# Two transformer layers: retention, differential attention, memory attention and SwiGLU feed-forward

A Trainium2 kernel in Tile, and a series of changes to it. Each change is traced through the code, then its result is given.

The kernel keeps the activations of 512 tokens in eight `xT` tiles and runs two layers, each an attention block followed by a feed-forward block. The operands of most fp32 products are split into a high and a low part, and the product is computed as three TensorE matmuls (`mm3`) into PSUM banks, and most feed-forward columns use a seven-product block scheme on half-token operands from `token_halves`. Python generators on the `Weave` heap place the ScalarE, Vector, GpSimd and DMA work between the matmuls; the heap's times only decide the order in which instructions are written down. Tiles share slots by tag (`wk`, `qk`, `zo`, `v`, `qc`, `wr` and others), and `take`, `need` and `give` keep a count of the pages in use for some of the tags. Semaphores follow from the tracked reads and writes of the tiles.

## The inputs

The reference program's inputs, by name, type and shape:

~~~text
x: float32 [1, 512, 1024]
mem: float32 [1, 256, 1024]
attn_norm_w: float32 [2, 1024]
w_in: float32 [2, 1024, 2560]
w_out: float32 [2, 1024, 1024]
mem_norm_w: float32 [1024]
w_mem_kv: float32 [2, 1024, 512]
mem_q_norm_w: float32 [2, 64]
mem_k_norm_w: float32 [2, 64]
ret_gn_w: float32 [1, 6, 128]
diff_q_norm_w: float32 [1, 64]
diff_k_norm_w: float32 [1, 64]
diff_lambda_q1: float32 [1, 64]
diff_lambda_k1: float32 [1, 64]
diff_lambda_q2: float32 [1, 64]
diff_lambda_k2: float32 [1, 64]
diff_subln_w: float32 [1, 128]
ffn_norm_w: float32 [2, 1024]
w_gate_up: float32 [2, 1024, 5632]
w_down: float32 [2, 2816, 1024]
~~~

## The kernel

This version passes the check below. Parts that the changes do not touch are left out, as marked.

~~~python
import heapq
import math
from contextlib import ExitStack
import numpy as np
import concourse.bass as bass
import concourse.tile as tile
from concourse import mybir
from concourse._compat import with_exitstack
from concourse.masks import make_identity
F32 = mybir.dt.float32
F32R = mybir.dt.float32r
AF = mybir.ActivationFunctionType
ALU = mybir.AluOpType
AX = mybir.AxisListType
P = 128
D = 1024
T = 512
M = 256
KT = D // P
TT = T // P
DEPTH = 2
H = 6
HM = 4
DH = 64
MAIN = 768
FFN = 2816
NF = FFN // P
EPS = 1e-6
LAM_INIT = 0.8 - 0.6 * math.exp(-0.3)
HALF = (slice(0, 64), slice(64, 128))
SUBS = ((0, 5), (5, 11), (11, 16), (16, 22))
HT = T // 2
KH = KT // 2
CW = 1024
C_ATT, C_FFN, C_MEM = 0, 16, 32
C_MQ, C_MK, C_GN, C_DQ, C_DK, C_SUB, C_LAM = 40, 42, 44, 50, 51, 52, 53
NPAR = C_LAM + 4 * DH
def in_blocks(layer):
    r = lambda a, n: list(range(a, a + n))
    if layer == 0:
        out = [("v1", r(1280, 256) + r(2304, 256)), ("v0", r(768, 512))]
        for p in range(3):
            out += [(f"q{p}", r(p * P, P)), (f"k{p}", r(384 + p * P, P))]
        out += [(f"g{h}", r(1536 + h * P, P)) for h in range(H)]
    else:
        q0, q1, q2 = [(f"qk{p}", r(p * 256, 256) + r(768 + p * 256, 256)) for p in range(3)]
        v0, v1, qc = ("v0", r(1536, 512)), ("v1", r(2048, 256)), ("qc", r(2304, 256))
        out = [qc, v0, q0, q1, q2, v1]
    return out
KV_AT = (2, 0)
def chunk_specs():
    specs = []
    r = lambda a, n: list(range(a, a + n))
    for l in range(DEPTH):
        for j, (name, cols) in enumerate(in_blocks(l)):
            if j == KV_AT[l]:
                for i in range(4):
                    specs.append((("kv", l, i), "w_mem_kv", l, i * 256, 2, r(0, 512)))
            n = len(cols) // P
            for i in range(n):
                specs.append((("in", l, name, i), "w_in", l, i * (D // n), KT // n, cols))
        for d in range(KT):
            specs.append((("out", l, d), "w_out", l, 0, KT, r(d * P, P)))
        for s, (f0, f1) in enumerate(SUBS):
            for f in range(f0, f1):
                for u in range(2):
                    if s == 0:
                        specs.append((("gu", l, f, u), "w_gate_up", l, 0, KT, r(u * FFN + f * P, P)))
                    else:
                        both = r(f * P, P) + r(FFN + f * P, P)
                        specs.append((("st", l, f, u), "w_gate_up", l, u * KH * P, KH, both))
    for l in range(DEPTH):
        for s, (f0, f1) in enumerate(SUBS):
            for d in range(KT):
                for z, (a, b) in enumerate(pieces(s)):
                    specs.append((("down", l, s, d, z), "w_down", l, (f0 + a) * P, b - a, r(d * P, P)))
    return specs
def pieces(s):
    n = SUBS[s][1] - SUBS[s][0]
    return (0, 3), (3, n)
def gaps(s):
    n = 3 * (SUBS[s][1] - SUBS[s][0])
    skip = max(0, n - 2 * KT)
    places = [[] for _ in range(n + 1)]
    for i, z in enumerate((d, z) for d in range(KT) for z in range(2)):
        places[min(i + skip, n)].append(z)
    return places
SPECS = chunk_specs()
INDEX = {s[0]: i for i, s in enumerate(SPECS)}
RING = INDEX["down", 0, 0, 0, 0]
NOUT = 4
DELAY = {("pe", "act"): 0.20, ("pe", "dve"): 0.20, ("act", "pe"): 0.23, ("act", "dve"): 0.14,
         ("act", "pool"): 0.17, ("dve", "pe"): 0.20, ("dve", "act"): 0.13, ("dve", "pool"): 0.16,
         ("dve", "dve"): 0.12, ("pool", "pe"): 0.20, ("pool", "dve"): 0.06, ("pool", "act"): 0.08}
EARLY = 0.1
BACKLOG = 4.0
LATER = 4.0
TURNS = ("wr", "wh", "wl")
def region(ap):
    step = ap.ap[0][0]
    lo = ap.offset % step
    return ap.tensor.name, lo, lo + 1 + sum(s * (n - 1) for s, n in ap.ap[1:])
def free_size(ap):
    n = 1
    for d in ap.shape[1:]:
        n *= d
    return n
class Weave:
    def __init__(self):
        self.n, self.q = 0, []
        self.clock = {"pe": 0.0, "dve": 0.0, "act": 0.0, "pool": 0.0, "dma": 0.0}
        self.written = {}
        self.slots, self.slot, self.seen = {}, {}, {}
        self.port = {"dve": [], "pool": []}
        self.last = self.cur = self.now = 0.0
    @property
    def t(self):
        return self.clock["pe"]
    def ready(self, *aps):
        return max([end + DELAY.get((by, "pe"), 2.0) for ap in aps for _, _, end, by in self.written[region(ap)[0]]])
    def add(self, gen, delay=0.2):
        heapq.heappush(self.q, (max(self.now, self.t) + delay, self.n, gen))
        self.n += 1
    def page(self, tag, bufs, name):
        slots = self.slots.setdefault(tag, [[0.0, "pe"] for _ in range(bufs)])
        self.slot[name] = old = slots[0] if tag in TURNS else min(slots)
        slots.append(slots.pop(0))
        self.written[name] = [(0, 1 << 20, *old)]
    def run(self, engine, us, outs, ins, port=False):
        start = self.clock[engine]
        banks = [self.seen.setdefault(region(ap)[0], {}) for ap in ins + outs if ap.tensor.name.startswith("ps_")]
# ... lines 132 to 159 left out
    def backlog(self):
        return max(self.clock["dve"], self.clock["act"]) - max(self.now, self.t)
    def step(self):
        due, _, gen = heapq.heappop(self.q)
        self.now = max(self.now, self.t, due - EARLY)
        self.cur = 0.0
        try:
            delay = next(gen)
        except StopIteration:
            return
        due = max(self.now, self.cur) if delay is None else self.now + max(delay, EARLY + 0.1)
        heapq.heappush(self.q, (due, self.n, gen))
        self.n += 1
    def pump(self):
        self.now = self.t
        while self.q and self.q[0][0] <= self.t + EARLY:
            self.step()
    def until(self, cond):
        self.now = self.t
        for _ in range(100000):
            if cond():
                return
            self.step()
        raise RuntimeError("the side streams wait for each other")
class Engine:
    def __init__(self, weave, name, engine):
        self.weave, self.name, self.engine = weave, name, engine
    def __getattr__(self, op):
        call = getattr(self.engine, op)
        def go(out, *args, **kw):
# ... lines 190 to 199 left out
            elif self.name == "pool":
                us = 0.3 + 0.165 * n if kw.get("op") == ALU.pow else 0.17 + 0.0021 * n
            elif self.name == "dma":
                us = n * P * 4 / 360e3
            else:
                us = 0.07 + 0.00104 * n + 0.06 * any(free_size(v) == 1 and n > 1 for v in ins[1:])
            if self.name == "dma":
                self.weave.clock["dma"] = max(self.weave.clock["dma"], self.weave.t, self.weave.now)
            wide = [v for v in ins if free_size(v) > 1 or n == 1]
            here = [not v.tensor.name.startswith("ps_") for v in wide]
            double = sum(here) > 1 or op == "tensor_scalar" and all(here)
            port = self.name == "pool" or self.name == "dve" and double
            self.weave.run(self.name, us, outs, ins, port)
            return call(out, *args, **kw)
        return go
@with_exitstack
def body(ctx: ExitStack, tc: tile.TileContext, x_d, mem_d, w_d, par_d, dec_d, ali_d, out_d):
    nc = tc.nc
    const = ctx.enter_context(tc.tile_pool(name="const", bufs=1))
    sb = ctx.enter_context(tc.tile_pool(name="sb", bufs=1))
    ps = ctx.enter_context(tc.tile_pool(name="ps", bufs=1, space=bass.MemoryType.PSUM))
    W = Weave()
    V, A, G = Engine(W, "dve", nc.vector), Engine(W, "act", nc.scalar), Engine(W, "pool", nc.gpsimd)
    TE, DMA = Engine(W, "pe", nc.tensor), Engine(W, "dma", nc.sync)
    uid = [0]
    def nm(s):
        uid[0] += 1
        return f"{s}_{uid[0]}"
    def page(tag, shape, bufs, dt=F32):
        z = sb.tile(shape, dt, tag=tag, name=nm(tag), bufs=bufs)
        W.page(tag, bufs, region(z[:, 0:1])[0])
        return z
    CAP = {"wk": 13, "qk": 16, "zo": 6, "tab": 3, "ps": 8, "acc": 6, "o": 2}
    free = dict(CAP)
    banks = [0.0] * CAP["ps"]
    def need(tag, n, also=None):
        W.until(lambda: free[tag] >= n and (also is None or free[also] >= n))
        for z in (tag, also) if also else (tag,):
            free[z] -= n
    def take(**tags):
        n = tags.get("ps", 0)
        while True:
            if any(free[tag] < n_ for tag, n_ in tags.items()):
                yield 0.3
                continue
            due = max(heapq.nsmallest(n, banks), default=0.0) + 0.2
            if not n or due <= max(W.now, W.t) + EARLY:
                break
            W.cur = due
            yield
        for tag, n in tags.items():
            free[tag] -= n
    def give(tag, n):
        free[tag] += n
        if tag == "ps":
            for _ in range(n):
                heapq.heappush(banks, W.last)
    def wk(shape, dt=F32):
        return page("wk", shape, CAP["wk"], dt)
    def qk(shape, dt=F32R):
        return page("qk", shape, CAP["qk"], dt)
    def zo(shape, dt=F32):
        return page("zo", shape, CAP["zo"], dt)
    def tab(shape):
        return page("tab", shape, 3)
    def small(n):
        return page("sm", [P, n], 32)
    def bank():
        b = ps.tile([P, 512], F32, tag="ps", name=nm("ps"), bufs=CAP["ps"])
        W.written[region(b[:, :])[0]] = [(0, 512, heapq.heappop(banks), "dve")]
        return b
    def acc():
        need("ps", 1, "acc")
        return bank()
    def f(ap):
        return ap.bitcast(F32)
    ident = const.tile([P, P], F32, name="ident")
    make_identity(nc, ident)
    ones_r = const.tile([P, P], F32R, name="ones")
    ones = f(ones_r)
    nc.vector.memset(ones, 1.0)
    mhalf = const.tile([P, 16], F32, name="mhalf")
    nc.vector.memset(mhalf, -0.5)
    mv = const.tile([P, 2, HM, 2, DH], F32R, name="mv")
    mkY = [const.tile([P, 2, M], F32R, name=f"mkY{c}") for c in range(2)]
    mkL = [const.tile([P, 2, M], F32R, name=f"mkL{c}") for c in range(2)]
    xT = [const.tile([P, T], F32, name=f"xT{k}") for k in range(KT)]
    par = const.tile([P, NPAR], F32, name="par")
    der = const.tile([P, 8], F32, name="der")
    def col(c):
        return par[:, c:c + 1]
    class Store(dict):
        def at(self, k):
            W.until(lambda: k in self)
            return self[k]
    def mm3(out, a, b, start, stop, weave=False, resume=False):
        (aH, aL), (bH, bL) = a, b
        for i, (l_, r_) in enumerate(((aH, bH), (aH, bL), (aL, bH))):
            TE.matmul(out, lhsT=l_, rhs=r_, start=start and i == 0, stop=stop and i == 2, skip_group_check=resume)
            if weave:
                W.pump()
    def mm3_pair(pair):
        for i, (l, r) in enumerate(((0, 0), (0, 1), (1, 0))):
            for out, a, b in pair:
                TE.matmul(out, lhsT=a[l], rhs=b[r], start=i == 0, stop=i == 2)
    def mm_stacked(outs, x, y, yl, xs, ys):
        for c, out in enumerate(outs):
            TE.matmul(out, lhsT=xs(x[c]), rhs=ys(y[c]), start=True, stop=False)
        for c, out in enumerate(outs):
            TE.matmul(out, lhsT=xs(x[c]), rhs=ys(yl[c]), start=False, stop=True)
    def transpose(out, src):
        TE.transpose(out, src, ident)
    def split_h(dH, src, scale=None):
        if scale is None:
            A.activation(dH, src, AF.Copy)
        else:
            A.activation(dH, src, AF.Copy, scale=scale)
    def split_l(dH, dL, src, scale=None):
        if scale is None:
            V.tensor_tensor(dL, src, f(dH), op=ALU.subtract)
        else:
            V.scalar_tensor_tensor(dL, src, scale, f(dH), op0=ALU.mult, op1=ALU.subtract)
    def split(*parts):
        for dH, _, *src in parts:
            split_h(dH, *src)
        yield
        for p in parts:
            split_l(*p)
    def stack(x, src, scale=None):
        rows = [(h, src[h]) if scale is None else (h, src[h], scale[h]) for h in HALF]
        for c, (h, *z) in enumerate(rows):
            split_h(x[c][h], *z)
        yield
        for c, (h, *z) in enumerate(rows):
            split_l(x[c][h], x[c][HALF[1 - c]], *z)
    def twice(y, yl, src, scale=None):
        rows = [(h, src[h]) if scale is None else (h, src[h], scale[h]) for h in HALF]
        for c, (h, *z) in enumerate(rows):
            for o in HALF:
                split_h(y[c][o], *z)
        yield
        for c, (h, *z) in enumerate(rows):
            for o in HALF:
                split_l(y[c][h], yl[c][o], *z)
    def power(dst, src, n):
        G.tensor_tensor(dst, src, mhalf[:, :n], op=ALU.pow)
    loaded, staged = {}, Store()
    def load_chunk(i):
        if i in loaded or i >= RING:
            return
        n = SPECS[i][4] * len(SPECS[i][5])
        raw = page("wr", [P, CW], 3)
        parts = 2 if i < 4 else 1
        cuts = [slice(j * n // parts, (j + 1) * n // parts) for j in range(parts)]
        for s in cuts:
            DMA.dma_start(raw[:, s], w_d[i][:, s])
            if i == 0:
                DMA.dma_start(xT[cuts.index(s)], x_d[cuts.index(s)])
        loaded[i] = raw, cuts, n
    begun, left = set(), set()
    def begin(i):
        if i not in begun and i < RING and SPECS[i][0][0] != "st":
            begun.add(i)
            if i < 3:
                load_chunk(i)
            W.add(split_chunk(i))
    def split_chunk(i):
# ... lines 367 to 392 left out
        load_chunk(i + 3)
    def chunk(*key, ahead=2):
        i = INDEX[key]
        for j in range(ahead + 1 if i > 2 else 2):
            begin(i + j)
        return staged.at(i)
    def xw_page():
        return page("xw", [P, T], 2 * KT, F32R)
    class Norm:
        pass
    def token_norm(srcs, ntok, out, bc=False, sq_sum=None, after=lambda: None):
        n = ntok // P
        if sq_sum is None:
# ... lines 406 to 456 left out
    class NormX:
        def __init__(self, c, bc=False, later=0.0):
            self.c, self.bc, self.xw, self.nrm, self.sums, self.later = c, bc, Store(), Norm(), 0, later
        def add(self, k):
            W.add(self.tile(k))
        def tile(self, k):
            W.cur = W.ready(xT[k])
            yield
            h_, l_ = xw_page(), xw_page()
            yield from split((h_, l_, xT[k], col(self.c + k)))
            self.xw[k] = h_, l_
            while k > 0 and self.sums == 0:
                yield 0.3
            if self.later:
                yield self.later
            yield from take(tab=1)
            sq = tab([P, T])
            A.activation(sq, xT[k], AF.Square)
            if k == 0:
                self.sq_sum = sq
            else:
                yield
                G.tensor_tensor(self.sq_sum, self.sq_sum, sq, op=ALU.add)
                give("tab", 1)
            self.sums += 1
            if self.sums == KT:
                W.add(token_norm(None, T, self.nrm, self.bc, self.sq_sum), 0.0)
    def tok_block(layer, name, xw, evac, first=False):
        accs = []
        for i in range(4):
            wH, wL = chunk("in", layer, name, i)
            order = [(t, kk) for t in range(TT) for kk in range(2)]
            for t, kk in sorted(order, key=lambda z: z[1]) if first and i < 3 else order:
                if i == 0 and kk == 0:
                    accs.append(acc())
                k, ts = 2 * i + kk, slice(t * P, (t + 1) * P)
                xH, xL = xw.at(k)
                mm3(accs[t], (xH[:, ts], xL[:, ts]), (wH[kk], wL[kk]), k == 0, k == KT - 1, True)
                if k == KT - 1:
                    W.add(evac(t, accs[t]))
    def tok_block_half(layer, name, xw, evac):
        ws = [chunk("in", layer, name, i, ahead=2 - i) for i in range(2)]
        for t in range(TT):
            a = acc()
            ts = slice(t * P, (t + 1) * P)
            for k in range(KT):
                w = ws[k // 4]
                xH, xL = xw.at(k)
                mm3(a[:, :256], (xH[:, ts], xL[:, ts]), (w[0][k % 4], w[1][k % 4]), k == 0, k == KT - 1, True)
            W.add(evac(t, a[:, :256]))
    def feat_tile(a, w, acts, first=True, last=True, cols=slice(0, T)):
        for i, (k, store, key) in enumerate(acts):
            act = [z[:, cols] for z in store.at(key)]
            mm3(a[:, cols], (w[0][k], w[1][k]), act, first and i == 0, last and i == len(acts) - 1, True)
    def every(store, n):
        return [(k, store, k) for k in range(n)]
    def group_norm(src, em, groups, dst):
        by = lambda z: z.rearrange("p (g d) -> p g d", d=DH)
        ms, mt, q = small(groups), small(groups), small(groups)
        V.tensor_reduce(ms, by(dst), axis=AX.X, op=ALU.add)
        V.tensor_scalar(mt, ms, 1.0 / DH, em, op0=ALU.mult, op1=ALU.add)
        yield
        power(q, mt, groups)
        yield
        V.tensor_tensor(by(dst), by(src), q.unsqueeze(2).to_broadcast([P, groups, DH]), op=ALU.mult)
    def head_norm(z, po, em):
        A.activation(z, po.rearrange("p (t e) -> p t e", t=TT), AF.Square)
        yield
        ms, mt, q = small(TT), small(TT), small(TT)
        V.tensor_reduce(ms, z, axis=AX.X, op=ALU.add)
        V.scalar_tensor_tensor(mt, ms, 1.0 / P, em, op0=ALU.mult, op1=ALU.add)
        yield
        power(q, mt, TT)
        yield
        V.tensor_tensor(z, po.rearrange("p (t e) -> p t e", t=TT), q.unsqueeze(2).to_broadcast([P, TT, P]), op=ALU.mult)
    def mem_load(layer):
        if layer == 0:
            free["qk"] -= 8
            hs, ls = [[qk([P, 2, M]) for _ in range(4)] for _ in range(2)]
        else:
            hs, ls = [[page("v", [P, 3, M], 8, F32R) for _ in range(3)] for _ in range(2)]
        raws = [zo([P, 2, M]) for _ in range(4)]
        free["zo"] -= 4
        n = 2 if layer == 0 else 3
        wm = Store()
        srcs = [raws[k // 2][:, k % 2, :] for k in range(KT)]
        flat = [z.rearrange("p a m -> p (a m)") for z in raws]
        def prepare(kp):
            W.cur = W.ready(flat[kp])
            yield
            ks = (2 * kp, 2 * kp + 1)
            parts = [(hs[k // n][:, k % n, :], ls[k // n][:, k % n, :]) for k in ks]
            yield from split(*((*p, srcs[k], col(C_MEM + k)) for p, k in zip(parts, ks)))
            wm.update(zip(ks, parts))
# ... lines 551 to 554 left out
    def mem_kv(layer, mem, mem_norm):
# ... lines 556 to 568 left out
        W.add(mem_side(layer, accs, flat, mem_norm))
    def mem_side(layer, accs, flat, nrm):
        parts = []
        for m in range(2):
# ... lines 573 to 621 left out
    def qc_pages():
        return page("qc", [P, 2, T], 2, F32R), page("qc", [P, 2, T], 2, F32R), []
# ... lines 624 to 707 left out
    def transpose_head(z):
        tb = bank()
        for t in range(TT):
            transpose(tb[:, t * P:(t + 1) * P], z[:, t, :])
        return tb
    def retention_layer(layer, first, mem_norm):
        xw, nrm = first.xw, first.nrm
        vt = [(page("v", [P, MAIN], 8, F32R), page("v", [P, MAIN], 8, F32R)) for _ in range(TT)]
# ... lines 716 to 718 left out
        def evac_v1(t, a):
            yield from take(wk=1)
            qn = wk([P, 256])
            vH, vL = vt[t][0][:, 512:], vt[t][1][:, 512:]
            split_h(vH, a[:, :256])
            A.activation(qn, a[:, 256:512], AF.Square)
            yield
            split_l(vH, vL, a[:, :256])
            vready.add((1, t))
            yield from qc_evac(layer, t, a[:, 256:512], nrm, qcs, qn)
        def evac_v0(t, a):
            yield from split((vt[t][0][:, :512], vt[t][1][:, :512], a))
            vready.add((0, t))
            give("ps", 1)
            give("acc", 1)
# ... lines 734 to 743 left out
        def evac_qk(name, a, res):
            n = 4 if name[0] == "q" else 2
            while free["qk"] < n + 5:
                yield 0.3
            yield from take(qk=n)
            pairs.add(name)
            z = [qk([P, T]) for _ in range(n)]
            yield from twice(z[:2], z[2:], a) if n == 4 else stack(z, a)
            give("ps", 1)
            give("acc", 1)
            res[name[0]] = z
        def qk_proj(p):
            res = {}
            for c in "qk":
                a = acc()
                feat_tile(a, chunk("in", layer, f"{c}{p}", 0), every(xw, KT))
                W.add(evac_qk(f"{c}{p}", a, res))
            return res
# ... lines 762 to 840 left out
        def out_pages():
            while free["qk"] < (2 if started[0] == H else 7 if "k2" in pairs else 13):
                yield 0.5
            yield from take(qk=2)
        def lane(p, res):
            while len(res) < 2:
                yield 0.5
            for h in (2 * p, 2 * p + 1):
                while started[0] < h or W.backlog() > BACKLOG:
                    yield 0.5
                W.add(attend(h, res))
                yield 1.0
# ... lines 853 to 872 left out
        return oT, om
    def diff_layer(layer, xw, nrm, mem_norm):
        lam, subw, dqn = der[:, 2:3], der[:, 3:4], der[:, 4:5]
        vt = [(page("v", [P, MAIN], 8, F32R), page("v", [P, MAIN], 8, F32R)) for _ in range(TT)]
        qcs = qc_pages()
        oT, om, vready = Store(), Store(), [set(), set()]
        def evac_v(i, t, a):
            while not hasattr(nrm, "r"):
                yield 0.5
            cols = slice(0, 512) if i == 0 else slice(512, MAIN)
            yield from split((vt[t][0][:, cols], vt[t][1][:, cols], a, nrm.r[:, t:t + 1]))
            give("ps", 1)
            give("acc", 1)
            vready[i].add(t)
        def evac_qk(res, t, a, ready):
            while not hasattr(nrm, "r"):
                yield 0.5
# ... lines 890 to 913 left out
        def qk_proj(p):
            res, ready = [], []
            tok_block(layer, f"qk{p}", xw, lambda t, a: evac_qk(res, t, a, ready))
            W.add(lane(p, res, ready))
# ... lines 918 to 1026 left out
        lanes, projected, valued = [], [], []
        def lane(p, res, ready):
            while not ready or len(lanes) < p:
                yield 0.3
# ... lines 1031 to 1061 left out
    def add_x(d, a, cols=slice(0, T)):
        V.tensor_tensor(xT[d][:, cols], a[:, cols], xT[d][:, cols], op=ALU.add)
        give("ps", 1)
        give("acc", 1)
    def out_proj(layer, oT, om, early, norm):
        late = [(h, oT, h) for h in range(H) if h not in early]
        early = [(h, oT, h) for h in early] + [(H + i, om, i) for i in range(2)]
# ... lines 1069 to 1081 left out
        for d in range(NOUT, KT):
# ... lines 1083 to 1086 left out
            if d < 6:
                norm.add(d)
        for tag in ("qk", "zo"):
            free[tag] = CAP[tag]
        for d in range(6, KT):
            norm.add(d)
    def swiglu(accs, nrm, key, ys, eng):
        while not hasattr(nrm, "bc"):
            yield 0.5
        yield from take(wk=2)
        gu = [wk([P, T]), wk([P, T])]
        for u in range(2):
            V.tensor_tensor(gu[u], accs[u], nrm.bc, op=ALU.mult)
            if u == 0:
                half = W.last
            give("ps", 1)
            give("acc", 1)
        W.cur = half + 0.13
        yield
        A.activation(gu[0], gu[0], AF.Silu)
        yield
        eng.tensor_tensor(gu[1], gu[0], gu[1], op=ALU.mult)
        yield
        o = zo if key < 3 else qk
        yH, yL = o([P, T], F32R), o([P, T], F32R)
        yield from split((yH, yL, gu[1]))
        give("wk", 2)
        ys[key] = yH, yL
    def token_halves(layer, norm, tb):
        while KT - 1 not in norm.xw:
            yield 1.0
        room = []
        for tag, n, bufs in (("v", 3, 8), ("qc", KH, 2)):
            for z in [page(tag, [P, n, HT], bufs, F32R) for _ in range(bufs)]:
                room += [z[:, i, :] for i in range(n)]
        a, b = slice(0, HT), slice(HT, T)
        for j in range(KH):
            x1, x2 = xT[j], xT[KH + j]
            w1, w2 = col(norm.c + j), col(norm.c + KH + j)
            yield from take(wk=3)
            z = [wk([P, T])[:, s] for _ in range(3) for s in (a, b)]
            A.activation(z[1], x1[:, b], AF.Copy, scale=w1)
            V.tensor_tensor(z[0], x1[:, a], x1[:, b], op=ALU.subtract)
            yield
            V.scalar_tensor_tensor(z[2], x2[:, b], w2, z[1], op0=ALU.mult, op1=ALU.subtract)
            V.scalar_tensor_tensor(z[3], x1[:, a], w1, z[2], op0=ALU.mult, op1=ALU.add)
            V.scalar_tensor_tensor(z[4], x2[:, a], w2, z[3], op0=ALU.mult, op1=ALU.subtract)
            parts = [(room.pop(), room.pop(), *src) for src in ((z[0], w1), (z[2],), (z[3], -1.0), (z[4], -1.0))]
            yield
            for part in parts:
                yield from split(part)
            give("wk", 3)
            tb[j] = [part[:2] for part in parts]
    def weight_ops(layer, order, ops, live):
        count, raws, sums = 0, {}, {}
        def pieces_in():
            for key in order:
                if key[0] == "down":
                    while len(raws) >= 3:
                        yield 0.3
                    yield from take(wk=1)
                    i = INDEX[key]
                    n = SPECS[i][4] * P
                    raws[key] = wk([P, T])[:, :n]
                    DMA.dma_start(raws[key], w_d[i][:, :n])
        W.add(pieces_in())
        def one(key, dH, dL, src, done):
            W.cur = max(W.ready(src), W.ready(dH) - 0.2)
            yield
            split_h(dH, src)
            yield
            split_l(dH, dL, src)
            n = dH.shape[1] // P
            ops[key] = [[z[:, k * P:(k + 1) * P] for k in range(n)] for z in (dH, dL)]
            done()
        def last(n, then):
            left_ = [n]
            def used():
                left_[0] -= 1
                if left_[0] == 0:
                    then()
            return used
        for key in order:
            while live[0] >= 6:
                yield 0.2
            live[0] += 1
            if key[0] == "down":
                while key not in raws:
                    yield 0.3
                src = raws[key]
                def done(key=key):
                    del raws[key]
                    give("wk", 1)
            else:
                _, _, fk, name = key
                i1, i2 = [INDEX["st", layer, fk, u] for u in range(2)]
                while i1 not in loaded or i2 not in loaded:
                    yield 0.3
                half = slice(0, T), slice(T, 2 * T)
                a11, a21, a12, a22 = [loaded[i][0][:, s] for i in (i1, i2) for s in half]
                if name == "a11":
                    used1 = last(2, lambda i=i1: load_chunk(i + 3))
                    used2 = last(3, lambda i=i2: load_chunk(i + 3))
                    src, done = a11, used1
                elif name == "s1":
                    W.cur = max(W.ready(a11), W.ready(a22))
                    yield
                    yield from take(wk=2)
                    s3, s1 = wk([P, T]), wk([P, T])
                    V.tensor_tensor(s1, a21, a22, op=ALU.add)
                    V.tensor_tensor(s3, a11, a21, op=ALU.add)
                    src, done = s1, last(2, lambda: give("wk", 1))
                    done1 = done
                elif name == "s2":
                    yield from take(wk=1)
                    src = s2 = wk([P, T])
                    V.tensor_tensor(s2, s1, a11, op=ALU.add)
                    done1()
                    used1()
                    done = done2 = last(2, lambda: give("wk", 1))
                elif name == "s4":
                    yield from take(wk=1)
                    src = wk([P, T])
# ... lines 1210 to 1212 left out
                    done = lambda: give("wk", 1)
                elif name == "s3":
                    src, done = s3, lambda: give("wk", 1)
                else:
                    src, done = (a12 if name == "a12" else a22), used2
            w = page(("wh", "wl")[count % 2], [P, CW], 3, F32R)
            count += 1
            n = src.shape[1]
            W.add(one(key, w[:, :n], w[:, T:T + n], src, done), 0.0)
            yield 0.1
    def gate_up_pair(layer, fk, norm, tb, ops, live, key, ys, fill):
        nrm = norm.nrm
        lo, hi = slice(0, HT), slice(HT, T)
        need("wk", 2)
        part = [wk([P, T]), wk([P, T])]
        st = {}
        def product(name, b, a, first, last):
            w = ops.at(("st", layer, fk, name))
            for j in range(KH):
                act = [z[:, HT * (b - 21):HT * (b - 20)] for z in norm.xw.at(KH + j)] if b in (21, 22) else \
                    [z[:, lo] for z in norm.xw.at(j)] if b == 11 else tb.at(j)[b]
                mm3(a[:, lo], (w[0][j], w[1][j]), act, first and j == 0, last and j == KH - 1, True, not first)
            live[0] -= 1
        def gate():
            while "z" not in st:
                yield 0.3
            yield from take(wk=1)
            g = st["g"] = wk([P, T])
            V.tensor_tensor(g[:, hi], st["z"][:, lo], part[0][:, hi], op=ALU.add)
            give("ps", 1)
            give("acc", 1)
            yield
            while "y" not in st:
                yield 0.2
            W.cur = W.ready(st["y"])
            yield
            V.tensor_tensor(g[:, lo], st["y"][:, lo], part[0][:, lo], op=ALU.add)
            give("ps", 1)
            give("acc", 1)
            give("wk", 1)
            V.tensor_tensor(g, g, nrm.bc, op=ALU.mult)
            yield
            A.activation(g, g, AF.Silu)
            st["gate"] = True
        def up():
            yield from take(wk=1)
            u = wk([P, T])
            V.scalar_tensor_tensor(u[:, lo], x[:, lo], -1.0, nrm.bc[:, lo], op0=ALU.mult, op1=ALU.mult)
            give("ps", 1)
            give("acc", 1)
            V.tensor_tensor(part[1][:, hi], part[1][:, lo], part[1][:, hi], op=ALU.add)
            V.scalar_tensor_tensor(u[:, hi], part[1][:, hi], -1.0, nrm.bc[:, hi], op0=ALU.mult, op1=ALU.mult)
            give("wk", 1)
            while "gate" not in st:
                yield 0.2
            yield
            V.tensor_tensor(u, st["g"], u, op=ALU.mult)
            yield
            o = zo if key[0] % 2 == 0 and key[1] < 3 else qk
            yH, yL = o([P, T], F32R), o([P, T], F32R)
            yield from split((yH, yL, u))
            give("wk", 2)
            ys[key[1]] = yH, yL
        x = acc()
        product("a11", 11, x, True, True)
        A.activation(part[0][:, lo], x[:, lo], AF.Copy)
        z = acc()
        product("s1", 0, z, True, True)
        A.activation(part[1][:, hi], z[:, lo], AF.Copy)
        fill()
        product("s2", 2, x, False, True)
        A.activation(part[0][:, hi], x[:, lo], AF.Copy)
        product("s4", 22, z, False, True)
        st["z"] = z
        W.add(gate())
        fill()
        product("s3", 1, x, False, True)
        A.activation(part[1][:, lo], x[:, lo], AF.Copy)
        y = acc()
        product("a12", 21, y, True, True)
        st["y"] = y
        fill()
        product("a22", 3, x, False, True)
        W.add(up())
    def ffn(layer, norm, finished):
        names = ("a11", "s1", None, "s2", "s4", None, "s3", "a12", None, "a22")
        order = []
        for s in range(1, len(SUBS) + 1):
            if s < len(SUBS):
                places = iter(gaps(s))
                for fk in range(*SUBS[s]):
                    for n_ in names:
                        order += [("st", layer, fk, n_)] if n_ else [("down", layer, s - 1, *p) for p in next(places)]
                order += [("down", layer, s - 1, *p) for p in next(places)]
            else:
                order += [("down", layer, s - 1, d, z) for d in range(KT) for z in range(2)]
        ops, live, tb, ys = Store(), [2], Store(), [Store() for _ in SUBS]
        W.add(token_halves(layer, norm, tb), 5.0)
        for i in range(*SUBS[0]):
            accs = [acc(), acc()]
            for u in range(2):
                w = chunk("gu", layer, i, u)
                if i == SUBS[0][1] - 1 and u == 1:
                    W.add(weight_ops(layer, order, ops, live), 0.0)
                feat_tile(accs[u], w, every(norm.xw, KT))
            W.add(swiglu(accs, norm.nrm, i, ys[0], G))
        live[0] -= 2
        downs = {}
        def down(s, d, z):
            if z == 0:
                downs[d] = acc()
            a, b = pieces(s)[z]
            w = ops.at(("down", layer, s, d, z))
            feat_tile(downs[d], w, [(k - a, ys[s], k) for k in range(a, b)], z == 0, z == 1)
            live[0] -= 1
            if z == 1:
                add_x(d, downs[d])
        for s in range(1, len(SUBS)):
            places = iter(gaps(s))
            def fill():
                for p in next(places):
                    down(s - 1, *p)
            for i, fk in enumerate(range(*SUBS[s])):
                gate_up_pair(layer, fk, norm, tb, ops, live, (s, i), ys[s], fill)
            fill()
        s = len(SUBS) - 1
        after = INDEX["st", layer, FFN // P - 1, 1] + 1
        for d in range(KT):
            if d >= KT - 2:
# ... lines 1342 to 1373 left out
    def lambda_():
        yield from take(wk=1)
        prod, lsum, lexp = wk([P, 2 * DH]), small(2), small(2)
        lv = par[:, C_LAM:].rearrange("p (a b d) -> p a b d", a=2, b=2)
        V.tensor_tensor(prod.rearrange("p (a d) -> p a d", a=2), lv[:, :, 0, :], lv[:, :, 1, :], op=ALU.mult)
        V.tensor_reduce(lsum, prod.rearrange("p (a d) -> p a d", a=2), axis=AX.X, op=ALU.add)
        give("wk", 1)
        yield
        A.activation(lexp, lsum, AF.Exp)
        yield
        V.tensor_tensor(der[:, 2:3], lexp[:, 1:2], lexp[:, 0:1], op=ALU.subtract)
        V.tensor_scalar(der[:, 2:3], der[:, 2:3], -LAM_INIT, None, op0=ALU.add)
# ... lines 1386 to 1392 left out
    def between(d):
        norms[2].add(d)
        if d == 0:
            mem.extend(mem_load(1))
# ... lines 1397 to 1414 left out
def lay_out(inp):
# ... lines 1416 to 1426 left out
    for l in range(DEPTH):
        par[:, C_ATT + 8 * l:C_ATT + 8 * l + 8] = inp["attn_norm_w"][l].reshape(KT, P).T
        par[:, C_FFN + 8 * l:C_FFN + 8 * l + 8] = inp["ffn_norm_w"][l].reshape(KT, P).T
        par[:, C_MQ + l] = np.tile(inp["mem_q_norm_w"][l], 2)
        par[:, C_MK + l] = np.tile(inp["mem_k_norm_w"][l], 2)
    par[:, C_MEM:C_MEM + 8] = inp["mem_norm_w"].reshape(KT, P).T
    par[:, C_GN:C_GN + H] = inp["ret_gn_w"][0].T
    par[:, C_DQ] = np.tile(inp["diff_q_norm_w"][0], 2)
    par[:, C_DK] = np.tile(inp["diff_k_norm_w"][0], 2)
# ... lines 1436 to 1439 left out
def kernel(**inputs):
# ... lines 1441 to 1446 left out
    aps = [nc.dram_tensor(k, a.shape, F32, kind="ExternalInput").ap() for k, a in arrays.items()]
    out = nc.dram_tensor("out_t", (KT, P, T), F32, kind="ExternalOutput").ap()
# ... lines 1449 to 1454 left out
~~~

## The check

Each version is built for the chip and then run in the instruction-level simulator with its race detector on. The run must end, and the outputs must be finite and agree with the reference within bounds. A version can fail by a data race (a PSUM bank conflict among them), a semaphore race, a deadlock, NaN or inf, wrong values, a read of memory that it has not written, or a refusal by the build. The simulator fills memory that was never written with NaN and refuses most reads of bytes that still belong to an earlier tile. Tile gives a tile its slot at its first write; tiles of one tag take their slots in the order in which the code first writes them, while other ready work may be reordered; a deadlock over slots is found when the kernel is built.

## Change 1, to the kernel above

~~~diff
--- before.py
+++ after.py
@@ -1307,7 +1307,7 @@
             else:
                 order += [("down", layer, s - 1, d, z) for d in range(KT) for z in range(2)]
         ops, live, tb, ys = Store(), [2], Store(), [Store() for _ in SUBS]
-        W.add(token_halves(layer, norm, tb), 5.0)
+        W.add(token_halves(layer, norm, tb), 1.0)
         for i in range(*SUBS[0]):
             accs = [acc(), acc()]
             for u in range(2):
@@ -1315,7 +1315,7 @@
                 if i == SUBS[0][1] - 1 and u == 1:
                     W.add(weight_ops(layer, order, ops, live), 0.0)
                 feat_tile(accs[u], w, every(norm.xw, KT))
-            W.add(swiglu(accs, norm.nrm, i, ys[0], G))
+            W.add(swiglu(accs, norm.nrm, i, ys[0], V))
         live[0] -= 2
         downs = {}
         def down(s, d, z):
~~~

The change starts `token_halves` after a delay of 1.0 instead of 5.0 and moves the gate-times-up multiply of `swiglu` from the GpSimd engine to the Vector engine. Two things are to be checked: whether the `wk` tiles that `token_halves` and `swiglu` hold together always find slots in first-write order, and whether the `v` and `qc` slots taken for `room` are released by their earlier readers.

`token_halves` reserves `take(wk=3)`, while its comprehension calls `wk` six times. `z[5]` is never written and takes no slot, so one set uses at most five. One generator walks `for j in range(KH)`, and a set's splits are all issued before `give("wk", 3)`, so two sets never overlap. Each `swiglu` writes two tiles, as `take(wk=2)` says. `CAP["acc"]` is 6, so three pairs can wait together, and a fourth still needs 48 matmuls. Five plus six is 11 of 13 slots. `weight_ops` is added only in the fifth pair, more than 200 matmuls on, while the four sets are 20 ScalarE and 32 Vector instructions of 256 columns.

The `room` pages still come after `while KT - 1 not in norm.xw`; the delay only starts the polling sooner. `xw[7]` is split from `xT[7]`, and `norm.add(7)` follows the projection loop of `out_proj`, which contracts all six heads of `oT` and both `om`. The readers of the old `v` and `qc` pages produced those operands or are matmuls of that projection itself, so they precede it. The `swiglu` multiply keeps its operands and dtype on Vector.

Verdict: it passes the check.

Result: the version passed the check.

## Change 2, to the kernel above

~~~diff
--- before.py
+++ after.py
@@ -476,7 +476,7 @@
                 self.sq_sum = sq
             else:
                 yield
-                G.tensor_tensor(self.sq_sum, self.sq_sum, sq, op=ALU.add)
+                (V if self.later else G).tensor_tensor(self.sq_sum, self.sq_sum, sq, op=ALU.add)
                 give("tab", 1)
             self.sums += 1
             if self.sums == KT:
@@ -514,7 +514,8 @@
         by = lambda z: z.rearrange("p (g d) -> p g d", d=DH)
         ms, mt, q = small(groups), small(groups), small(groups)
         V.tensor_reduce(ms, by(dst), axis=AX.X, op=ALU.add)
-        V.tensor_scalar(mt, ms, 1.0 / DH, em, op0=ALU.mult, op1=ALU.add)
+        yield
+        A.activation(mt, ms, AF.Identity, scale=1.0 / DH, bias=em)
         yield
         power(q, mt, groups)
         yield
~~~

The change puts the running `sq_sum` addition on the Vector engine when `later` is set, and computes `mt` in `group_norm` by a ScalarE activation after an added yield. Two things are to be checked: whether `em` as bias and `1.0 / DH` as scale give the same per-partition `mt`, and whether the `sm` tiles, first written across the added yield, always obtain slots.

The replaced line computed `ms * (1.0 / DH) + em`, with `em` a scalar operand, the same for all columns of a partition. An ScalarE activation computes func(scale * in + bias), and `AF.Identity` returns its argument, so `scale=1.0 / DH` and `bias=em` give the same sum for every group column. Identity is among the cheap functions present in every table set. The activation reads the tile that `V.tensor_reduce` wrote, a tracked dependence across engines, so the value is the former one up to rounding.

A call has three `sm` tiles among 32 slots: `ms` is first written before the new yield, `mt` after it, `q` one yield later. `ms` is last read by the activation that writes `mt`, `mt` by `power`, `q` by the closing multiply, so a call holds at most two slots at once and 16 interleaved calls fit. The token blocks feeding evacuations hold at most `CAP["acc"]`, 6 accumulators, and `mem_side` makes its two calls one after the other; even two calls for each of the 6 and one more need 26 slots. The `sq_sum` addition keeps its operands and its `give("tab", 1)` directly after it.

Verdict: it passes the check.

Result: the version passed the check.

## Change 3, to the kernel above

~~~diff
--- before.py
+++ after.py
@@ -292,10 +292,10 @@
         def at(self, k):
             W.until(lambda: k in self)
             return self[k]
-    def mm3(out, a, b, start, stop, weave=False, resume=False):
+    def mm3(out, a, b, start, stop, weave=False):
         (aH, aL), (bH, bL) = a, b
         for i, (l_, r_) in enumerate(((aH, bH), (aH, bL), (aL, bH))):
-            TE.matmul(out, lhsT=l_, rhs=r_, start=start and i == 0, stop=stop and i == 2, skip_group_check=resume)
+            TE.matmul(out, lhsT=l_, rhs=r_, start=start and i == 0, stop=stop and i == 2)
             if weave:
                 W.pump()
     def mm3_pair(pair):
@@ -1115,10 +1115,8 @@
     def token_halves(layer, norm, tb):
         while KT - 1 not in norm.xw:
             yield 1.0
-        room = []
-        for tag, n, bufs in (("v", 3, 8), ("qc", KH, 2)):
-            for z in [page(tag, [P, n, HT], bufs, F32R) for _ in range(bufs)]:
-                room += [z[:, i, :] for i in range(n)]
+        room = [page("v", [P, 3, HT], 8, F32R)[:, i, :] for _ in range(8) for i in range(3)]
+        room += [page("qc", [P, KH, HT], 2, F32R)[:, i, :] for _ in range(2) for i in range(KH)]
         a, b = slice(0, HT), slice(HT, T)
         for j in range(KH):
             x1, x2 = xT[j], xT[KH + j]
@@ -1231,7 +1229,7 @@
             for j in range(KH):
                 act = [z[:, HT * (b - 21):HT * (b - 20)] for z in norm.xw.at(KH + j)] if b in (21, 22) else \
                     [z[:, lo] for z in norm.xw.at(j)] if b == 11 else tb.at(j)[b]
-                mm3(a[:, lo], (w[0][j], w[1][j]), act, first and j == 0, last and j == KH - 1, True, not first)
+                mm3(a[:, lo], (w[0][j], w[1][j]), act, first and j == 0, last and j == KH - 1, True)
             live[0] -= 1
         def gate():
             while "z" not in st:
~~~

The change drops the `skip_group_check` argument from `mm3` and its callers, and rewrites the building of `room` as two list comprehensions. Two things are to be checked: whether `room` draws no more simultaneously live tiles from `v` and `qc` than their 8 and 2 slots, and whether a `product` with `first` False may resume a stopped group in `x` or `z` without that argument.

The new comprehensions call `page` once for every slice: 24 `v` pages for 8 slots and 8 `qc` pages for 2, each using a single slice. `room.pop()` takes from the end, so the first set draws `qc` pages only. Its first split writes one page for `dH` and one for `dL`, and both `qc` slots are taken. These are `tb[0][0]`, read by `product("s1", 0, z, True, True)` in every pair from 5 to 21.

The second split's `split_h` needs a third `qc` page. A slot is freed only after the last pair's `s1` product. That pair needs PSUM banks which earlier pairs release, and pair 5 releases `x` in `up` only after `s2`, `s3` and `a22`. Those read `tb[0][2]`, `tb[0][1]` and `tb[0][3]`, which are the blocked split and the splits behind it. The circle closes.

For the second place, `a11` stops the group in `x`, and `s2` resumes it with `start=False`, no longer exempt from the group check. Whether that would be refused does not decide the result, since the deadlock comes first: that matmul reads `tb.at(0)[2]`, which is never produced.

Verdict: it deadlocks.

Result: the version deadlocked.

~~~text
DeadlockException: Deadlock detected!
Tile wr_543_2267 (needed by I-2268, InstDMACopy from kernel.py::213) is waiting for a slot of tag 'wr' of pool 'sb' (bufs=3); all of that tag's slots are held by wr_483_2106, wr_487_2134, wr_498_2185.
Tile qc_528_2227 (needed by I-2262, InstActivation from kernel.py::213) is waiting for a slot of tag 'qc' of pool 'sb' (bufs=2); all of that tag's slots are held by qc_529_2228, qc_530_2229.
If the tiles on a line above must be live at the same time, raise bufs= for their tag or give some of them another tag.
  line 1447, in kernel: with tile.TileContext(nc) as tc, tc.manual_schedule():
~~~

## Change 4, on top of change 2

~~~diff
--- before.py
+++ after.py
@@ -28,7 +28,7 @@
 EPS = 1e-6
 LAM_INIT = 0.8 - 0.6 * math.exp(-0.3)
 HALF = (slice(0, 64), slice(64, 128))
-SUBS = ((0, 5), (5, 11), (11, 16), (16, 22))
+SUBS = ((0, 2), (2, 10), (10, 14), (14, 22))
 HT = T // 2
 KH = KT // 2
 CW = 1024
@@ -77,14 +77,15 @@
     return specs
 def pieces(s):
     n = SUBS[s][1] - SUBS[s][0]
-    return (0, 3), (3, n)
+    return (0, (n + 1) // 2), ((n + 1) // 2, n)
 def gaps(s):
     n = 3 * (SUBS[s][1] - SUBS[s][0])
-    skip = max(0, n - 2 * KT)
     places = [[] for _ in range(n + 1)]
     for i, z in enumerate((d, z) for d in range(KT) for z in range(2)):
-        places[min(i + skip, n)].append(z)
+        places[min(n, 3 + i * (n - 1) // (2 * KT))].append(z)
     return places
+def y_tag(s, i):
+    return "qk" if s % 2 else "zo" if i < 3 else "tab" if s and i == 3 else "qk"
 SPECS = chunk_specs()
 INDEX = {s[0]: i for i, s in enumerate(SPECS)}
 RING = INDEX["down", 0, 0, 0, 0]
@@ -262,6 +263,9 @@
         return page("zo", shape, CAP["zo"], dt)
     def tab(shape):
         return page("tab", shape, 3)
+    def y_page(s, i):
+        tag = y_tag(s, i)
+        return page(tag, [P, T], CAP[tag], F32R)
     def small(n):
         return page("sm", [P, n], 32)
     def bank():
@@ -1108,20 +1112,19 @@
         yield
         eng.tensor_tensor(gu[1], gu[0], gu[1], op=ALU.mult)
         yield
-        o = zo if key < 3 else qk
-        yH, yL = o([P, T], F32R), o([P, T], F32R)
+        yH, yL = y_page(0, key), y_page(0, key)
         yield from split((yH, yL, gu[1]))
         give("wk", 2)
         ys[key] = yH, yL
     def token_halves(layer, norm, tb):
-        while KT - 1 not in norm.xw:
-            yield 1.0
         room = []
         for tag, n, bufs in (("v", 3, 8), ("qc", KH, 2)):
             for z in [page(tag, [P, n, HT], bufs, F32R) for _ in range(bufs)]:
                 room += [z[:, i, :] for i in range(n)]
         a, b = slice(0, HT), slice(HT, T)
-        for j in range(KH):
+        def sums(j):
+            while KH + j not in norm.xw:
+                yield 0.5
             x1, x2 = xT[j], xT[KH + j]
             w1, w2 = col(norm.c + j), col(norm.c + KH + j)
             yield from take(wk=3)
@@ -1138,6 +1141,9 @@
                 yield from split(part)
             give("wk", 3)
             tb[j] = [part[:2] for part in parts]
+        for j in range(KH):
+            W.add(sums(j), 0.0)
+            yield 0.4
     def weight_ops(layer, order, ops, live):
         count, raws, sums = 0, {}, {}
         def pieces_in():
@@ -1269,8 +1275,7 @@
             yield
             V.tensor_tensor(u, st["g"], u, op=ALU.mult)
             yield
-            o = zo if key[0] % 2 == 0 and key[1] < 3 else qk
-            yH, yL = o([P, T], F32R), o([P, T], F32R)
+            yH, yL = y_page(*key), y_page(*key)
             yield from split((yH, yL, u))
             give("wk", 2)
             ys[key[1]] = yH, yL
@@ -1308,7 +1313,7 @@
             else:
                 order += [("down", layer, s - 1, d, z) for d in range(KT) for z in range(2)]
         ops, live, tb, ys = Store(), [2], Store(), [Store() for _ in SUBS]
-        W.add(token_halves(layer, norm, tb), 5.0)
+        W.add(token_halves(layer, norm, tb), 1.0)
         for i in range(*SUBS[0]):
             accs = [acc(), acc()]
             for u in range(2):
@@ -1316,7 +1321,7 @@
                 if i == SUBS[0][1] - 1 and u == 1:
                     W.add(weight_ops(layer, order, ops, live), 0.0)
                 feat_tile(accs[u], w, every(norm.xw, KT))
-            W.add(swiglu(accs, norm.nrm, i, ys[0], G))
+            W.add(swiglu(accs, norm.nrm, i, ys[0], V))
         live[0] -= 2
         downs = {}
         def down(s, d, z):
~~~

The change resizes `SUBS`, respaces the down projections, assigns result pages through `y_tag`, runs `token_halves` as four overlapping `sums` generators, and moves the `swiglu` multiply to the Vector engine. Two things are to be checked: whether the `wk` tiles that overlapping `sums` generators keep live fit the 13 slots in first-write order, and whether the pages chosen by `y_tag` are free when rewritten.

Each `sums(j)` reserves `take(wk=3)`, but its comprehension makes six tiles and five are written, `z[0]` to `z[4]`. Four generators start 0.4 apart, and 4 x 3 = 12 passes the count of 13. The first `split_l` of `sums(0)` follows three chained Vector operations, about 0.40 each by the printed cost, and a scaled ScalarE copy of about 0.49. Behind that chain, the subtraction of `sums(2)` takes only 0.34, so its second block is placed first; `sums(3)` has then written `z[1]` and `z[0]`.

Live at that point are `z[0]`, `z[2]`, `z[3]`, `z[4]` of `sums(0)` and of `sums(1)`, three tiles of `sums(2)` and two of `sums(3)`: 13. `z[4]` of `sums(2)` is the fourteenth. Each holder is last read by a later `split_l`, or, for `z[1]` of `sums(3)`, by the write of its `z[2]`. All are Vector instructions, and `tc.manual_schedule()` makes each engine issue its instructions in the order written, so they stand behind the blocked write.

The `y_tag` pages fit: eight results take 16 `qk` slots, after `down` has read the former ones.

Verdict: it deadlocks.

Result: the version deadlocked.

~~~text
DeadlockException: Deadlock detected!
Tile wk_524_2210 (needed by I-2243, InstTensorScalarPtr from kernel.py::214) is waiting for a slot of tag 'wk' of pool 'sb' (bufs=13); all of that tag's slots are held by wk_505_2178, wk_507_2180, wk_508_2181, wk_509_2182, wk_513_2191, wk_515_2193, wk_516_2194, wk_517_2195, wk_520_2206, wk_522_2208, wk_523_2209, wk_526_2219, wk_527_2220.
Tile wr_535_2271 (needed by I-2272, InstDMACopy from kernel.py::214) is waiting for a slot of tag 'wr' of pool 'sb' (bufs=3); all of that tag's slots are held by wr_483_2106, wr_487_2134, wr_532_2234.
If the tiles on a line above must be live at the same time, raise bufs= for their tag or give some of them another tag.
  line 1455, in kernel: with tile.TileContext(nc) as tc, tc.manual_schedule():
~~~

## Change 5, on top of change 2

This one passes the check and is taken as given; a later change starts from it.

~~~diff
--- before.py
+++ after.py
@@ -28,7 +28,7 @@
 EPS = 1e-6
 LAM_INIT = 0.8 - 0.6 * math.exp(-0.3)
 HALF = (slice(0, 64), slice(64, 128))
-SUBS = ((0, 5), (5, 11), (11, 16), (16, 22))
+SUBS = ((0, 3), (3, 10), (10, 15), (15, 22))
 HT = T // 2
 KH = KT // 2
 CW = 1024
@@ -77,14 +77,15 @@
     return specs
 def pieces(s):
     n = SUBS[s][1] - SUBS[s][0]
-    return (0, 3), (3, n)
+    return (0, (n + 1) // 2), ((n + 1) // 2, n)
 def gaps(s):
     n = 3 * (SUBS[s][1] - SUBS[s][0])
-    skip = max(0, n - 2 * KT)
     places = [[] for _ in range(n + 1)]
     for i, z in enumerate((d, z) for d in range(KT) for z in range(2)):
-        places[min(i + skip, n)].append(z)
+        places[1 + i * n // (2 * KT)].append(z)
     return places
+def y_tag(s, i):
+    return "qk" if s % 2 else "zo" if i < 3 else "tab" if s and i == 3 else "qk"
 SPECS = chunk_specs()
 INDEX = {s[0]: i for i, s in enumerate(SPECS)}
 RING = INDEX["down", 0, 0, 0, 0]
@@ -95,6 +96,7 @@
 EARLY = 0.1
 BACKLOG = 4.0
 LATER = 4.0
+AHEAD = 1
 TURNS = ("wr", "wh", "wl")
 def region(ap):
     step = ap.ap[0][0]
@@ -221,6 +223,7 @@
     W = Weave()
     V, A, G = Engine(W, "dve", nc.vector), Engine(W, "act", nc.scalar), Engine(W, "pool", nc.gpsimd)
     TE, DMA = Engine(W, "pe", nc.tensor), Engine(W, "dma", nc.sync)
+    ADD = Engine(W, "dma", nc.gpsimd)
     uid = [0]
     def nm(s):
         uid[0] += 1
@@ -262,6 +265,9 @@
         return page("zo", shape, CAP["zo"], dt)
     def tab(shape):
         return page("tab", shape, 3)
+    def y_page(s, i):
+        tag = y_tag(s, i)
+        return page(tag, [P, T], CAP[tag], F32R)
     def small(n):
         return page("sm", [P, n], 32)
     def bank():
@@ -1108,24 +1114,23 @@
         yield
         eng.tensor_tensor(gu[1], gu[0], gu[1], op=ALU.mult)
         yield
-        o = zo if key < 3 else qk
-        yH, yL = o([P, T], F32R), o([P, T], F32R)
+        yH, yL = y_page(0, key), y_page(0, key)
         yield from split((yH, yL, gu[1]))
         give("wk", 2)
         ys[key] = yH, yL
     def token_halves(layer, norm, tb):
-        while KT - 1 not in norm.xw:
-            yield 1.0
         room = []
         for tag, n, bufs in (("v", 3, 8), ("qc", KH, 2)):
             for z in [page(tag, [P, n, HT], bufs, F32R) for _ in range(bufs)]:
                 room += [z[:, i, :] for i in range(n)]
         a, b = slice(0, HT), slice(HT, T)
-        for j in range(KH):
+        def sums(j):
+            while KH + j not in norm.xw:
+                yield 0.5
             x1, x2 = xT[j], xT[KH + j]
             w1, w2 = col(norm.c + j), col(norm.c + KH + j)
             yield from take(wk=3)
-            z = [wk([P, T])[:, s] for _ in range(3) for s in (a, b)]
+            z = [w[:, s] for w in [wk([P, T]) for _ in range(3)] for s in (a, b)]
             A.activation(z[1], x1[:, b], AF.Copy, scale=w1)
             V.tensor_tensor(z[0], x1[:, a], x1[:, b], op=ALU.subtract)
             yield
@@ -1138,7 +1143,24 @@
                 yield from split(part)
             give("wk", 3)
             tb[j] = [part[:2] for part in parts]
-    def weight_ops(layer, order, ops, live):
+        for j in range(KH):
+            W.add(sums(j), 0.0)
+            yield 3.0
+    def sums_in(layer, first):
+        for fk in range(SUBS[0][1], NF):
+            while len(first) >= AHEAD:
+                yield 0.3
+            yield from take(wk=2)
+            i1, i2 = [INDEX["st", layer, fk, u] for u in range(2)]
+            s1, s3 = wk([P, T]), wk([P, T])
+            DMA.dma_start(s1, w_d[i1][:, T:2 * T])
+            DMA.dma_start(s3, w_d[i1][:, :T])
+            W.cur = W.ready(s3)
+            yield
+            ADD.dma_start(s1, w_d[i2][:, T:2 * T], accum_op=ALU.add)
+            ADD.dma_start(s3, w_d[i1][:, T:2 * T], accum_op=ALU.add)
+            first[fk] = s1, s3
+    def weight_ops(layer, order, ops, live, first):
         count, raws, sums = 0, {}, {}
         def pieces_in():
             for key in order:
@@ -1190,12 +1212,9 @@
                     used2 = last(3, lambda i=i2: load_chunk(i + 3))
                     src, done = a11, used1
                 elif name == "s1":
-                    W.cur = max(W.ready(a11), W.ready(a22))
-                    yield
-                    yield from take(wk=2)
-                    s3, s1 = wk([P, T]), wk([P, T])
-                    V.tensor_tensor(s1, a21, a22, op=ALU.add)
-                    V.tensor_tensor(s3, a11, a21, op=ALU.add)
+                    while fk not in first:
+                        yield 0.2
+                    s1, s3 = first.pop(fk)
                     src, done = s1, last(2, lambda: give("wk", 1))
                     done1 = done
                 elif name == "s2":
@@ -1269,8 +1288,7 @@
             yield
             V.tensor_tensor(u, st["g"], u, op=ALU.mult)
             yield
-            o = zo if key[0] % 2 == 0 and key[1] < 3 else qk
-            yH, yL = o([P, T], F32R), o([P, T], F32R)
+            yH, yL = y_page(*key), y_page(*key)
             yield from split((yH, yL, u))
             give("wk", 2)
             ys[key[1]] = yH, yL
@@ -1307,16 +1325,17 @@
                 order += [("down", layer, s - 1, *p) for p in next(places)]
             else:
                 order += [("down", layer, s - 1, d, z) for d in range(KT) for z in range(2)]
-        ops, live, tb, ys = Store(), [2], Store(), [Store() for _ in SUBS]
-        W.add(token_halves(layer, norm, tb), 5.0)
+        ops, live, tb, ys, first = Store(), [2], Store(), [Store() for _ in SUBS], {}
+        W.add(sums_in(layer, first), 10.0)
+        W.add(token_halves(layer, norm, tb), 1.0)
         for i in range(*SUBS[0]):
             accs = [acc(), acc()]
             for u in range(2):
                 w = chunk("gu", layer, i, u)
                 if i == SUBS[0][1] - 1 and u == 1:
-                    W.add(weight_ops(layer, order, ops, live), 0.0)
+                    W.add(weight_ops(layer, order, ops, live, first), 0.0)
                 feat_tile(accs[u], w, every(norm.xw, KT))
-            W.add(swiglu(accs, norm.nrm, i, ys[0], G))
+            W.add(swiglu(accs, norm.nrm, i, ys[0], V))
         live[0] -= 2
         downs = {}
         def down(s, d, z):
~~~

## Change 6, to the kernel above

~~~diff
--- before.py
+++ after.py
@@ -1286,7 +1286,7 @@
         st["z"] = z
         W.add(gate())
         fill()
-        product("s3", 1, x, False, True)
+        product("s3", 1, x, False, False)
         A.activation(part[1][:, lo], x[:, lo], AF.Copy)
         y = acc()
         product("a12", 21, y, True, True)
~~~

The change passes `last` as False for the `s3` product, so that its final matmul into `x` no longer carries the stop flag. Two things are to be checked: whether the activation copying `x` into `part[1][:, lo]` may read the bank while its accumulation group is open, and whether the `a22` product then adds onto that same partial sum and closes the group.

`x` receives four products of 12 matmuls: `a11`, `s2`, `s3`, `a22`. With the change, the twelfth matmul of `s3` has `stop` False, and the next access of `x` is `A.activation(part[1][:, lo], x[:, lo], AF.Copy)`. It reads what the matmuls wrote, so it waits for the last of them. `a12` goes to `y`, another bank, and `a22` writes `x`, so it waits for the activation. Engines never meet in the bank. The Trainium skill's PSUM page allows a synchronised read in the middle of an accumulation group and finds no effect of the last-matmul flag on the hardware, so the copied value is the same.

Of these four only `a11` sends `start` True, for `j == 0` and `i == 0`. It sets the written-bits of the 256 columns `lo`, and no other group uses this bank. `a22` is called with `first` False, so all 12 of its matmuls have `start` False and add onto the partial sum; `not first` keeps `skip_group_check` True. Its `last` is True, so its final matmul carries the stop. `up` then reads the complete sum.

Verdict: it passes the check.

Result: the version passed the check.

## Change 7, on top of change 5

~~~diff
--- before.py
+++ after.py
@@ -482,7 +482,7 @@
                 self.sq_sum = sq
             else:
                 yield
-                (V if self.later else G).tensor_tensor(self.sq_sum, self.sq_sum, sq, op=ALU.add)
+                G.tensor_tensor(self.sq_sum, self.sq_sum, sq, op=ALU.add)
                 give("tab", 1)
             self.sums += 1
             if self.sums == KT:
@@ -520,8 +520,7 @@
         by = lambda z: z.rearrange("p (g d) -> p g d", d=DH)
         ms, mt, q = small(groups), small(groups), small(groups)
         V.tensor_reduce(ms, by(dst), axis=AX.X, op=ALU.add)
-        yield
-        A.activation(mt, ms, AF.Identity, scale=1.0 / DH, bias=em)
+        V.tensor_scalar(mt, ms, 1.0 / DH, em, op0=ALU.mult, op1=ALU.add)
         yield
         power(q, mt, groups)
         yield
~~~

The change returns the `sq_sum` addition to the GpSimd engine in every case and computes `mt` in `group_norm` by a Vector `tensor_scalar` directly after the reduction, without the yield between. Two things are to be checked: whether `mt` is ordered after `ms` and keeps its value, and whether the `tab` tiles for `sq` and `sq_sum` still obtain slots beside the pages that `y_tag` puts there.

`V.tensor_reduce` writes `ms`, and the next line, `V.tensor_scalar(mt, ms, 1.0 / DH, em, op0=ALU.mult, op1=ALU.add)`, reads it. Both run on Vector, where adjacency alone does not make a read after write safe. The read of `ms` is tracked, however, and gets its semaphore; the removed yield ordered nothing on the chip. The value is `ms / 64 + em`, the expression that the activation formed. `ms` and `mt` are first written one after the other among 32 `sm` slots.

`tab` has 3 slots. `y_tag` returns `"tab"` only for `s` 2 and `i` 3, two pages. In the norm, `take(tab=1)` bounds the squares, and `give("tab", 1)` still follows the addition, now on GpSimd with the same tiles. The norm of this feed-forward finishes its eight sums before `token_norm` is added, long before that pair. The next norm reads `xT[d]` after the last sub-block's `down`. All 16 `down` calls that read sub-block 2 lie in `gaps(3)`, the last at place 1 + 15 * 21 // 16 = 20 of 21. Each first write thus finds slots whose readers are placed earlier.

Verdict: it passes the check.

Result: the version passed the check.

## Change 8, on top of change 2

~~~diff
--- before.py
+++ after.py
@@ -28,7 +28,7 @@
 EPS = 1e-6
 LAM_INIT = 0.8 - 0.6 * math.exp(-0.3)
 HALF = (slice(0, 64), slice(64, 128))
-SUBS = ((0, 5), (5, 11), (11, 16), (16, 22))
+SUBS = ((0, 2), (2, 10), (10, 14), (14, 22))
 HT = T // 2
 KH = KT // 2
 CW = 1024
@@ -77,14 +77,15 @@
     return specs
 def pieces(s):
     n = SUBS[s][1] - SUBS[s][0]
-    return (0, 3), (3, n)
+    return (0, (n + 1) // 2), ((n + 1) // 2, n)
 def gaps(s):
     n = 3 * (SUBS[s][1] - SUBS[s][0])
-    skip = max(0, n - 2 * KT)
     places = [[] for _ in range(n + 1)]
     for i, z in enumerate((d, z) for d in range(KT) for z in range(2)):
-        places[min(i + skip, n)].append(z)
+        places[1 + i * n // (2 * KT)].append(z)
     return places
+def y_tag(s, i):
+    return "qk" if s % 2 else "zo" if i < 3 else "tab" if s and i == 3 else "qk"
 SPECS = chunk_specs()
 INDEX = {s[0]: i for i, s in enumerate(SPECS)}
 RING = INDEX["down", 0, 0, 0, 0]
@@ -95,6 +96,7 @@
 EARLY = 0.1
 BACKLOG = 4.0
 LATER = 4.0
+AHEAD = 1
 TURNS = ("wr", "wh", "wl")
 def region(ap):
     step = ap.ap[0][0]
@@ -262,6 +264,9 @@
         return page("zo", shape, CAP["zo"], dt)
     def tab(shape):
         return page("tab", shape, 3)
+    def y_page(s, i):
+        tag = y_tag(s, i)
+        return page(tag, [P, T], CAP[tag], F32R)
     def small(n):
         return page("sm", [P, n], 32)
     def bank():
@@ -1108,20 +1113,19 @@
         yield
         eng.tensor_tensor(gu[1], gu[0], gu[1], op=ALU.mult)
         yield
-        o = zo if key < 3 else qk
-        yH, yL = o([P, T], F32R), o([P, T], F32R)
+        yH, yL = y_page(0, key), y_page(0, key)
         yield from split((yH, yL, gu[1]))
         give("wk", 2)
         ys[key] = yH, yL
     def token_halves(layer, norm, tb):
-        while KT - 1 not in norm.xw:
-            yield 1.0
         room = []
         for tag, n, bufs in (("v", 3, 8), ("qc", KH, 2)):
             for z in [page(tag, [P, n, HT], bufs, F32R) for _ in range(bufs)]:
                 room += [z[:, i, :] for i in range(n)]
         a, b = slice(0, HT), slice(HT, T)
-        for j in range(KH):
+        def sums(j):
+            while KH + j not in norm.xw:
+                yield 0.5
             x1, x2 = xT[j], xT[KH + j]
             w1, w2 = col(norm.c + j), col(norm.c + KH + j)
             yield from take(wk=3)
@@ -1138,6 +1142,9 @@
                 yield from split(part)
             give("wk", 3)
             tb[j] = [part[:2] for part in parts]
+        for j in range(KH):
+            W.add(sums(j), 0.0)
+            yield 0.4
     def weight_ops(layer, order, ops, live):
         count, raws, sums = 0, {}, {}
         def pieces_in():
@@ -1269,8 +1276,7 @@
             yield
             V.tensor_tensor(u, st["g"], u, op=ALU.mult)
             yield
-            o = zo if key[0] % 2 == 0 and key[1] < 3 else qk
-            yH, yL = o([P, T], F32R), o([P, T], F32R)
+            yH, yL = y_page(*key), y_page(*key)
             yield from split((yH, yL, u))
             give("wk", 2)
             ys[key[1]] = yH, yL
@@ -1308,7 +1314,7 @@
             else:
                 order += [("down", layer, s - 1, d, z) for d in range(KT) for z in range(2)]
         ops, live, tb, ys = Store(), [2], Store(), [Store() for _ in SUBS]
-        W.add(token_halves(layer, norm, tb), 5.0)
+        W.add(token_halves(layer, norm, tb), 1.0)
         for i in range(*SUBS[0]):
             accs = [acc(), acc()]
             for u in range(2):
@@ -1316,7 +1322,7 @@
                 if i == SUBS[0][1] - 1 and u == 1:
                     W.add(weight_ops(layer, order, ops, live), 0.0)
                 feat_tile(accs[u], w, every(norm.xw, KT))
-            W.add(swiglu(accs, norm.nrm, i, ys[0], G))
+            W.add(swiglu(accs, norm.nrm, i, ys[0], V))
         live[0] -= 2
         downs = {}
         def down(s, d, z):
~~~

The change resizes `SUBS`, spaces the down projections from the second gap on, assigns result pages through `y_tag`, overlaps four `sums` generators, and moves the `swiglu` multiply to the Vector engine. Two things are to be checked: whether the `wk` tiles live across those generators fit the 13 slots in first-write order, and whether every `down` placed by `gaps` finds its `ys` entries and weights obtainable.

The comprehension in `sums` runs `wk([P, T])` for every pair of `_` and `s`: six tiles against `take(wk=3)`, with `z[5]` alone never written. `yield 0.4` starts four generators close together, and the count sees 12 of 13. `sums(0)` can issue its first `split_l` only after its chain of three Vector operations and a ScalarE copy of about 0.49. The subtraction of `sums(2)` ends 0.34 after that chain, so its second block is placed before that `split_l`.

By then `sums(0)` and `sums(1)` hold four tiles each (`z[0]`, `z[2]`, `z[3]`, `z[4]`), `sums(3)` holds `z[0]` and `z[1]`, and `sums(2)` has written `z[0]`, `z[2]`, `z[3]`: 13. Its `scalar_tensor_tensor` into `z[4]` needs another slot. The releases are later `split_l` calls and, for `z[1]` of `sums(3)`, the write of its `z[2]`; all are queued behind the blocked write on Vector, whose written order `tc.manual_schedule()` fixes. Nothing is freed.

For the second place, the last `down` falls at 1 + 15 * 24 // 16 = 23 of 24, or 12 of 12, and `order` uses the same `gaps`.

Verdict: it deadlocks.

Result: the version deadlocked.

~~~text
DeadlockException: Deadlock detected!
Tile wk_524_2210 (needed by I-2243, InstTensorScalarPtr from kernel.py::215) is waiting for a slot of tag 'wk' of pool 'sb' (bufs=13); all of that tag's slots are held by wk_505_2178, wk_507_2180, wk_508_2181, wk_509_2182, wk_513_2191, wk_515_2193, wk_516_2194, wk_517_2195, wk_520_2206, wk_522_2208, wk_523_2209, wk_526_2219, wk_527_2220.
Tile wr_535_2271 (needed by I-2272, InstDMACopy from kernel.py::215) is waiting for a slot of tag 'wr' of pool 'sb' (bufs=3); all of that tag's slots are held by wr_483_2106, wr_487_2134, wr_532_2234.
If the tiles on a line above must be live at the same time, raise bufs= for their tag or give some of them another tag.
  line 1456, in kernel: with tile.TileContext(nc) as tc, tc.manual_schedule():
~~~
